# A change to a kernel

A Trainium2 kernel in Tile for eight cores. Each change is traced through the code before it is run; then its result is given, and at the end why.

## The inputs

From the reference program:

~~~python
D_MODEL = 1024
BATCH = 1
SEQ = 512
DEPTH = 1
D_CONV = 512
CONV_GROUPS = 8
CONV_WIDTH = 3
HG_HEADS = 4
HG_KD = 128
HG_VD = 128
D_HG = HG_HEADS * HG_KD
D_MIX = D_CONV + D_HG
D_IN = 3 * D_CONV + 4 * D_HG
CHUNK = 32
PEER_HEADS = 8
N_KEYS = 128
N_EXPERTS = N_KEYS * N_KEYS
D_QUERY = 256
HALF_Q = D_QUERY // 2
PEER_TOPK = 16
TOKEN_BLOCK = 128
EPS = 1e-6
kernel_name = "hymba_conv_hgrn2_peer_block"
_drawn_inputs = setup_float32
def setup_float32(seed: int = 0) -> dict:
    key = jax.random.key(0)
    ks = jax.random.split(key, 16)
    f32 = jnp.float32
    nrm = lambda k, shp: jax.random.normal(k, shp, f32)
    return {
        "x": nrm(ks[0], (BATCH, SEQ, D_MODEL)),
        "norm_mix": 1.0 + 0.02 * nrm(ks[1], (DEPTH, D_MODEL)),
        "w_in": nrm(ks[2], (DEPTH, D_MODEL, D_IN)) * D_MODEL ** -0.5,
        "conv_w": nrm(ks[3], (DEPTH, CONV_WIDTH, D_CONV)) * CONV_WIDTH ** -0.5,
        "conv_gain": 1.0 + 0.02 * nrm(ks[4], (DEPTH, D_CONV)),
        "hg_lb_logits": 0.1 * nrm(ks[5], (DEPTH + 1, D_HG)),
        "hg_gain": 1.0 + 0.02 * nrm(ks[6], (DEPTH, HG_VD)),
        "w_out": nrm(ks[7], (DEPTH, D_MIX, D_MODEL)) * D_MIX ** -0.5,
        "norm_ffn": 1.0 + 0.02 * nrm(ks[8], (DEPTH, D_MODEL)),
        "peer_wq": nrm(ks[9], (DEPTH, D_MODEL, PEER_HEADS * D_QUERY)) * D_MODEL ** -0.5,
        "peer_keys": nrm(ks[10], (DEPTH, PEER_HEADS, 2, N_KEYS, HALF_Q)) * HALF_Q ** -0.5,
        "peer_u": nrm(ks[11], (DEPTH, N_EXPERTS, D_MODEL)) * D_MODEL ** -0.5,
        "peer_v": nrm(ks[12], (DEPTH, N_EXPERTS, D_MODEL)) * PEER_HEADS ** -0.5,
        "norm_f": 1.0 + 0.02 * nrm(ks[13], (D_MODEL,)),
    }
def setup_float32(seed=0):
    import zlib
    import numpy as np
    out = dict(_drawn_inputs(seed))
    spreads = {}
    factors = {'conv_gain': 8.456,
     'hg_lb_logits': 5.408,
     'hg_gain': 12.493,
     'norm_ffn': 8.644,
     'norm_f': 7.547}
    for name, (base, spread) in spreads.items():
        noise = np.random.default_rng([zlib.crc32(name.encode()), seed]).standard_normal(out[name].shape)
        drawn = base * np.exp(spread * noise) if base else spread * noise
        out[name] = __import__('jax').numpy.asarray(drawn.astype(out[name].dtype))
    for name, factor in factors.items():
        out[name] = (out[name] * factor).astype(out[name].dtype)
    return out
def setup_inputs():
    return {k: jnp.asarray(v).astype(jnp.bfloat16) for k, v in setup_float32(0).items()}
~~~

## The kernel

This version passes the check below.

~~~python
import math
from contextlib import ExitStack
from concourse import mybir
import concourse.bass as bass
BF = mybir.dt.bfloat16
F32 = mybir.dt.float32
U32 = mybir.dt.uint32
U16 = mybir.dt.uint16
U8 = mybir.dt.uint8
AF = mybir.ActivationFunctionType
OP = mybir.AluOpType
EPS = 1e-6
G8 = [list(range(8))]
ALL = ("core_a", "core_b", "hbm")
def input_shard_spec():
    return {
        "conv_w": (None, None, ALL),
        "conv_gain": (None, ALL),
        "hg_lb_logits": (None, ("core_a", "core_b")),
        "hg_gain": (None, "hbm"),
        "peer_wq": (None, None, ALL),
        "peer_keys": (None, ALL, None, None, None),
        "peer_u": (None, ALL, None),
        "peer_v": (None, ALL, None),
    }
NB = 1
TB = 512 // NB
TO = 64 // NB
ND = 128 // TO
DW = 1024 // ND
NJ = DW // 128
NT = TB // 128
NC = TB // 32
GB = 4 // NB
CB = [(0, 1, 16), (1, 1, 8), (2, 2, 5), (4, 4, 3), (8, 8, 1)]
NCAND = sum(na * nb for _, na, nb in CB)
def kernel(tc, ins, outs):
    nc = tc.nc
    with ExitStack() as st:
        body(st, tc, nc, ins, outs)
def body(st, tc, nc, ins, outs):
    cst = st.enter_context(tc.sbuf_pool(name="cst", bufs=1))
    wk = st.enter_context(tc.sbuf_pool(name="wk", bufs=1))
    mstack = ExitStack()
    mp = mstack.enter_context(tc.sbuf_pool(name="mp", bufs=1))
    ps = st.enter_context(tc.psum_pool(name="ps", bufs=1))
    dr = st.enter_context(tc.tile_pool(name="dr", bufs=1, space=bass.MemoryType.DRAM))
    def bank(name, k, dt=F32):
        return ps.tile([128, 512 if dt == F32 else 1024], dt, name=name, tag=f"k{k}", bufs=1)
    def after(later, *earlier):
        for e in earlier:
            tc.add_manual_dep(later.ins, e.ins.name, mybir.DependencyInfo(mybir.DependencyClass.NoSync, mybir.DependencyReason.DATA), reason="order")
        return later
    class InOrder:
        def __init__(self, eng):
            self.eng, self.last = eng, None
        def __getattr__(self, name):
            fn = getattr(self.eng, name)
            def call(*a, **k):
                got = fn(*a, **k)
                if self.last is not None:
                    after(got, self.last)
                self.last = got
                return got
            return call
    ve, ac, pe = InOrder(nc.vector), InOrder(nc.scalar), InOrder(nc.tensor)
    prm = cst.tile([24, 128], BF, name="prm")
    ve.memset(prm[:], 0.0)
    ac.preload_act_table_set("sigmoid_and_others")
    def coll(o, i, op=None, stream=None, **kw):
        red = "reduce" in kw
        with tc.collective(replica_groups=G8, shared_outs=[o], shared_ins=[i] if red else [], sems=1, stream=stream) as cc:
            if red:
                kw["op"] = op
            inc = cc.remote_dma_broadcast_einops(o, i, remote_sem=cc.sems[0], **kw)
            cc.wait_inc(cc.sems[0], inc, acquire=[o], acquire_for_writing=[i] if red else [])
    x_in = ins["x"][0]
    xt = mp.tile([128, 4, 1024], BF, name="xt")
    for t in range(4):
        nc.sync.dma_start(out=xt[:, t], in_=x_in[t * 128:(t + 1) * 128, :])
    nc.sync.dma_start(out=prm[0:8, :], in_=ins["norm_mix"][0].rearrange("(a b) -> a b", b=128))
    nc.sync.dma_start(out=prm[8:16, :], in_=ins["norm_ffn"][0].rearrange("(a b) -> a b", b=128))
    pid = nc.sync.partition_id()
    hid = pid // 2
    wt = mp.tile([128, 8, 576], BF, name="wt")
    wr = ins["w_in"][0].rearrange("(k p) c -> p k c", p=128)
    for dst, off, n, idx in ((0, 2048, 128, hid), (256, 512, 64, pid), (320, 2560, 64, pid), (128, 1536, 128, hid),
                             (384, 0, 64, pid), (448, 3072, 64, pid), (512, 1024, 64, pid)):
        nc.sync.dma_start(out=wt[:, :, dst:dst + n], in_=wr[:, :, bass.ds(idx * n + off, n)])
    wq = mp.tile([128, 8, 256], BF, name="wq")
    nc.sync.dma_start(out=wq[:], in_=ins["peer_wq"][0].rearrange("(k p) c -> p k c", p=128))
    kys = mp.tile([128, 2, 128], BF, name="kys")
    nc.sync.dma_start(out=kys[:], in_=ins["peer_keys"][0, 0].rearrange("t n d -> n t d"))
    vs = wk.tile([128, 16, 1024], BF, name="vs")
    u_src = ins["peer_u"][0].rearrange("(i e) d -> e i d", e=128)
    v_src = ins["peer_v"][0].rearrange("(i e) d -> e i d", e=128)
    for c4 in range(2):
        nc.sync.dma_start(out=vs[:, c4 * 4:(c4 + 1) * 4], in_=u_src[:, c4 * 4:(c4 + 1) * 4])
    xown = mp.tile([128, DW], BF, name="xown")
    for d in range(ND):
        nc.sync.dma_start(out=xown[d * TO:(d + 1) * TO, :], in_=x_in[bass.ds(pid * TO, TO), d * DW:(d + 1) * DW])
    wo = mp.tile([128, 8, 1024], BF, name="wo")
    for hf in range(2):
        nc.sync.dma_start(out=wo[hf * 64:(hf + 1) * 64],
                          in_=ins["w_out"][0, hf * 512:(hf + 1) * 512].rearrange("(r p) d -> p r d", p=64))
    gf = cst.tile([64, 256], BF, name="gf")
    for h in range(2):
        nc.sync.dma_start(out=gf[h * 32:(h + 1) * 32], in_=ins["norm_f"].rearrange("(f h c) -> h f c", f=2, h=2)[h]
                          .unsqueeze(0).to_broadcast([16, 2, 256]))
    gp = InOrder(nc.gpsimd)
    idn = cst.tile([128, 128], BF, name="idn")
    gp.memset(idn[:], 0.0)
    gp.affine_select(idn[:], idn[:], pattern=[[-1, 128]], compare_op=OP.not_equal, fill=1.0, base=0, channel_multiplier=1)
    gp.dma_start(out=prm[20:22, :], in_=ins["hg_lb_logits"][:, :])
    gp.dma_start(out=prm[16:19, 0:64], in_=ins["conv_w"][0])
    gp.dma_start(out=prm[19:20, 0:64], in_=ins["conv_gain"][:, :])
    gp.dma_start(out=prm[22:23, 64:128], in_=ins["hg_gain"][:, :])
    mhalf = cst.tile([128, 4], F32, name="mhalf")
    gp.memset(mhalf[:], -0.5)
    qsc = cst.tile([128, 1], F32, name="qsc")
    gp.memset(qsc[:], -0.5 * math.log(128.0))
    epst = cst.tile([128, 1], F32, name="epst")
    gp.memset(epst[:], EPS)
    def late_constants():
        ones = cst.tile([128, 64], BF, name="ones")
        gp.memset(ones[:], 1.0)
        rmask = cst.tile([128, 16, 32], F32, name="rmask")
        gp.memset(rmask[:], 1.0)
        gp.memset(rmask[:, :, 0:1], 0.0)
        mask4 = cst.tile([128, 4], BF, name="mask4")
        gp.memset(mask4[:], 1.0)
        gp.affine_select(mask4[:], mask4[:], pattern=[[-32, 4]], compare_op=OP.is_ge, fill=0.0, base=0, channel_multiplier=1)
        gp.affine_select(mask4[:], mask4[:], pattern=[[32, 4]], compare_op=OP.is_ge, fill=0.0, base=31, channel_multiplier=-1)
        cmask = cst.tile([128, 128], BF, name="cmask")
        gp.memset(cmask[:], 1.0)
        gp.affine_select(cmask[:], cmask[:], pattern=[[1, 128]], compare_op=OP.is_ge, fill=0.0, base=0, channel_multiplier=-1)
        for j in range(1, 4):
            gp.affine_select(cmask[:, j * 32:(j + 1) * 32], cmask[:, j * 32:(j + 1) * 32], pattern=[[0, 32]],
                             compare_op=OP.is_ge, fill=0.0, base=-32 * j, channel_multiplier=1)
        pairm = cst.tile([128, ND, TO], F32, name="pairm")
        gp.memset(pairm[:], 0.0)
        for k in range(ND):
            gp.affine_select(pairm[:], pairm[:], pattern=[[0, ND], [-1, TO]], compare_op=OP.not_equal, fill=1.0,
                             base=-TO * k, channel_multiplier=1)
        pair8 = cst.tile([64, 2, 16, 2], F32, name="pair8")
        gp.memset(pair8[:], 0.0)
        for h in range(2):
            for f in range(2):
                gp.affine_select(pair8[:], pair8[:], pattern=[[0, 2], [-2, 16], [0, 2]], compare_op=OP.not_equal, fill=1.0,
                                 base=-32 * h - f, channel_multiplier=1)
        return ones, rmask, mask4, cmask, pairm, pair8
    ht = mp.tile([128, 8, TB], BF, name="ht")
    ss = mp.tile([128, NT], F32, name="ss")
    rs = mp.tile([128, NT], F32, name="rs")
    def sumsq(t, lo, hi, eng, acc):
        junk = mp.tile([128, 1024], BF, name="junk", bufs=2)
        if eng is ac:
            ac.activation(junk[:, lo:hi], xt[:, t, lo:hi], AF.Square, accum_out=acc)
        else:
            ve.scalar_tensor_tensor(junk[:, lo:hi], xt[:, t, lo:hi], 1.0, xt[:, t, lo:hi], op0=OP.mult, op1=OP.mult, accum_out=acc)
    sumsq(0, 0, 1024, ac, ss[:, 0:1])
    sumsq(1, 0, 1024, ve, ss[:, 1:2])
    ve.tensor_scalar(rs[:, 0:2], ss[:, 0:2], 1.0 / 1024, EPS, op0=OP.mult, op1=OP.add)
    gp.tensor_tensor(rs[:, 0:2], rs[:, 0:2], mhalf[:, 0:2], op=OP.pow)
    sumsq(2, 0, 1024, ac, ss[:, 2:3])
    sumsq(3, 0, 1024, ve, ss[:, 3:4])
    ac.activation(xt[:, 0], xt[:, 0], AF.Copy, scale=rs[:, 0:1])
    ve.tensor_scalar(xt[:, 1], xt[:, 1], rs[:, 1:2], None, op0=OP.mult)
    ve.tensor_scalar(rs[:, 2:4], ss[:, 2:4], 1.0 / 1024, EPS, op0=OP.mult, op1=OP.add)
    gp.tensor_tensor(rs[:, 2:4], rs[:, 2:4], mhalf[:, 0:2], op=OP.pow)
    tps = [bank("tp", k2, BF) for k2 in range(4)]
    def x_transposes(ts):
        for k2 in range(4):
            for kk in range(2):
                for t in ts:
                    o0 = kk * 512 + t * 128
                    k = k2 * 2 + kk
                    pe.transpose(tps[k2][:, o0:o0 + 128], xt[:, t, k * 128:(k + 1) * 128], idn[:])
    x_transposes((1,))
    x_transposes((0,))
    ve.tensor_scalar(xt[:, 2], xt[:, 2], rs[:, 2:3], None, op0=OP.mult)
    ve.tensor_scalar(xt[:, 3], xt[:, 3], rs[:, 3:4], None, op0=OP.mult)
    pp = bank("pp", 7, BF)
    pe.transpose(pp[:, 0:24], prm[:], idn[0:24, 0:24])
    prc = cst.tile([128, 24], F32, name="prc")
    ve.tensor_copy(prc[:], pp[:, 0:24])
    lbd = cst.tile([128, 3], F32, name="lbd")
    ve.tensor_sub(lbd[:, 1:2], prc[:, 20:21], prc[:, 21:22])
    ac.activation(lbd[:, 0:1], lbd[:, 1:2], AF.Sigmoid)
    x_transposes((2, 3))
    ones, rmask, mask4, cmask, pairm, pair8 = late_constants()
    dg = cst.tile([64, 3, 64], BF, name="dg")
    for j in range(3):
        gp.tensor_scalar(dg[:, j], idn[0:64, 0:64], prc[0:64, 16 + j:17 + j], None, op0=OP.mult)
    for k in (0, 2, 1, 3, 4, 6, 5, 7):
        src = tps[k // 2][:, k % 2 * 512:(k % 2 + 1) * 512]
        if k in (2, 3, 6):
            ac.activation(ht[:, k], src, AF.Copy, scale=prc[:, k:k + 1])
        else:
            ve.tensor_scalar(ht[:, k], src, prc[:, k:k + 1], None, op0=OP.mult)
    ve.tensor_scalar(lbd[:, 1:2], lbd[:, 0:1], -1.0, 1.0, op0=OP.mult, op1=OP.add)
    ve.tensor_scalar(lbd[:, 2:3], lbd[:, 0:1], -1.0, None, op0=OP.add)
    mh = wk.tile([128, 8, 256], BF, name="mh")
    wqT = mp.tile([128, 2, 8, 128], BF, name="wqT")
    kyT = mp.tile([128, 2, 128], BF, name="kyT")
    def evac(eng, out, in_):
        if eng is ac:
            ac.activation(out, in_, AF.Copy)
        else:
            ve.tensor_copy(out, in_)
    tqs = {}
    def wq_turn(p, k_):
        tqs[p] = bank("tq", k_, BF)
        for k in range(8):
            pe.transpose(tqs[p][:, k * 128:(k + 1) * 128], wq[:, k, p * 128:(p + 1) * 128], idn[:])
    def wq_keep(p, eng):
        evac(eng, wqT[:, p].rearrange("p a b -> p (a b)"), tqs[p][:])
    def prep_ky(k_, eng):
        tp = bank("tky", k_, BF)
        for p in range(2):
            pe.transpose(tp[:, p * 128:(p + 1) * 128], kys[:, p], idn[:])
        evac(eng, kyT[:].rearrange("p a b -> p (a b)"), tp[:, 0:256])
    pms = {}
    def mh_mul(k, k_):
        pm = pms[k] = bank("pm", k_)
        for kk in range(2):
            for p in range(2):
                o0 = kk * 256 + p * 128
                pe.matmul(pm[:, o0:o0 + 128], lhsT=wqT[:, p, k + kk], rhs=kyT[:, p], start=True, stop=True)
    def mh_keep(k, eng):
        evac(eng, mh[:, k:k + 2].rearrange("p a b -> p (a b)"), pms[k][:])
    ut = wk.tile([128, 16, 8, 128], BF, name="ut")
    hold = []
    tus = {}
    def u_turn(i, k_):
        tus[i] = bank("tu", k_, BF)
        for k in range(8):
            pe.transpose(tus[i][:, k * 128:(k + 1) * 128], vs[:, i, k * 128:(k + 1) * 128], idn[:])
    def u_keep(i, eng):
        evac(eng, ut[:, i].rearrange("p a b -> p (a b)"), tus[i][:])
    def proj_part(p, c0, m, k0, k1):
        for k in range(k0, k1):
            pe.matmul(p[0:m, 0:TB], lhsT=wt[:, k, c0:c0 + m], rhs=ht[:, k], start=(k == 0), stop=(k == 7))
    def proj(c0, m, name, tag):
        p = bank(name, tag)
        for k in range(8):
            pe.matmul(p[0:m, 0:TB], lhsT=wt[:, k, c0:c0 + m], rhs=ht[:, k], start=(k == 0), stop=(k == 7))
        return p
    pf = proj(0, 128, "pf", 4)
    sf = mp.tile([128, TB], F32, name="sf")
    ac.activation(sf[:], pf[:, 0:TB], AF.Sigmoid)
    ac.preload_act_table_set("natural_log_exp_and_others")
    kh = mp.tile([128, TB], F32, name="kh")
    ve.tensor_scalar(kh[:], sf[:], lbd[:, 2:3], lbd[:, 1:2], op0=OP.mult, op1=OP.add)
    lf = mp.tile([128, TB], F32, name="lf")
    ac.activation(lf[:], sf[:], AF.Ln, bias=lbd[:, 0:1], scale=lbd[:, 1:2])
    phv = proj(256, 128, "phv", 7)
    vT = mp.tile([128, TB], BF, name="vT")
    ve.tensor_copy(vT[:], phv[:, 0:TB])
    gc = mp.tile([128, TB], F32, name="gc")
    ve.tensor_tensor_scan(gc[:], rmask[:].rearrange("p a b -> p (a b)")[:, 0:TB], lf[:], 0.0, op0=OP.mult, op1=OP.add)
    pq = bank("pq", 5)
    proj_part(pq, 128, 128, 0, 4)
    tv = bank("tv", 0, BF)
    for t in range(NT):
        pe.transpose(tv[:, t * 64:(t + 1) * 64], vT[64:128, t * 128:(t + 1) * 128], idn[64:128, 64:128])
    proj_part(pq, 128, 128, 4, 8)
    vn = mp.tile([128, NT, 64], BF, name="vn")
    ac.activation(vn[:].rearrange("p a b -> p (a b)"), tv[:, 0:NT * 64], AF.Copy)
    em = mp.tile([128, TB], F32, name="em")
    ac.activation(em[:], gc[:], AF.Exp, scale=-1.0)
    eg = mp.tile([128, TB], F32, name="eg")
    ac.activation(eg[:], gc[:], AF.Exp, bias=qsc[:])
    ac.preload_act_table_set("silu_and_others")
    vb = mp.tile([128, NT, 4, 64], BF, name="vb")
    dec = mp.tile([128, 32, NC], F32, name="dec")
    gp.memset(dec[:, :, 0:1], 0.0)
    pay = mp.tile([128, 8, 2, TO], BF, name="pay")
    gp.memset(pay[0:64, :, 1], 0.0)
    for t in range(NT):
        (ve if t < 2 else gp).tensor_tensor(vb[:, t], vn[:, t].unsqueeze(1).to_broadcast([128, 4, 64]),
                                            mask4[:].unsqueeze(2).to_broadcast([128, 4, 64]), op=OP.mult)
    gp.tensor_scalar(dec[:, :, 1:NC], eg[:].rearrange("p (n c) -> p n c", c=32)[:, 0:NC - 1, 31:32]
                     .rearrange("p n o -> p o n").to_broadcast([128, 32, NC - 1]), 128.0 ** 0.5, None, op0=OP.mult)
    kd = mp.tile([128, TB], BF, name="kd")
    ve.tensor_mul(kd[:], kh[:], em[:])
    pcg = bank("pcg", 6)
    proj_part(pcg, 384, 128, 0, 5)
    tk = bank("tk", 1, BF)
    for t in range(NT):
        pe.transpose(tk[:, t * 128:(t + 1) * 128], kd[:, t * 128:(t + 1) * 128], idn[:])
    proj_part(pcg, 384, 128, 5, 8)
    kn = mp.tile([128, NT, 128], BF, name="kn")
    ve.tensor_copy(kn[:].rearrange("p a b -> p (a b)"), tk[:, 0:TB])
    sst = mp.tile([128, 64, NC], BF, name="sst")
    kvp, kvs = [], []
    for v2 in range(2):
        kv = bank("kv", 2 + v2)
        kvs.append(kv[:, 0:32 * NC].rearrange("p (v n) -> p n v", n=NC))
        ve.memset(kvs[v2][:, 0], 0.0)
        kvp.append(kv)
    for v2 in range(2):
        for t in range(NT):
            n = 4 if t < NT - 1 else 3
            pe.matmul(kvs[v2][:, 1 + 4 * t:1 + 4 * t + n], lhsT=kn[:, t], rhs=vb[:, t, 0:n, v2 * 32:(v2 + 1) * 32],
                      start=True, stop=True, skip_group_check=True)
    pb = bank("pb", 0)
    proj_part(pb, 512, 64, 0, 8)
    bb = mp.tile([64, TB], F32, name="bb")
    sq = mp.tile([128, TB], F32, name="sq")
    ac.activation(sq[:], pq[:, 0:TB], AF.Silu)
    def state_scan(v2):
        ve.tensor_tensor_scan(sst[:, v2 * 32:(v2 + 1) * 32].rearrange("p v n -> p (v n)"), kvp[v2][:, 0:32 * NC],
                              dec[:].rearrange("p a b -> p (a b)"), 0.0, op0=OP.add, op1=OP.mult)
    uu = mp.tile([64, TB + 2], BF, name="uu")
    ve.memset(uu[:, 0:2], 0.0)
    ve.tensor_mul(uu[:, 2:], vT[0:64], pcg[0:64, 0:TB])
    sg = mp.tile([128, TB], F32, name="sg")
    ac.activation(sg[64:128], pcg[64:128, 0:TB], AF.Silu)
    ac.preload_act_table_set("natural_log_exp_and_others")
    qd = mp.tile([128, TB], BF, name="qd")
    ve.tensor_mul(qd[:], sq[:], eg[:])
    state_scan(0)
    pa = bank("pa", 4)
    for t in range(NT):
        pe.matmul(pa[:, t * 128:(t + 1) * 128], lhsT=kd[:, t * 128:(t + 1) * 128],
                  rhs=qd[:, t * 128:(t + 1) * 128], start=True, stop=True)
    state_scan(1)
    at = mp.tile([128, NT, 128], BF, name="at")
    ve.tensor_tensor(at[:], pa[:, 0:TB].rearrange("p (a b) -> p a b", b=128),
                     cmask[:].unsqueeze(1).to_broadcast([128, NT, 128]), op=OP.mult)
    pc = bank("pc", 7)
    for j in range(3):
        pe.matmul(pc[0:64, 0:TB], lhsT=dg[:, j], rhs=uu[:, j:j + TB], start=(j == 0), stop=(j == 2))
    ac.activation(bb[:], pb[0:64, 0:TB], AF.Copy)
    yy = mp.tile([64, TB], F32, name="yy")
    ve.tensor_mul(yy[:], bb[:], pc[0:64, 0:TB])
    po = bank("po", 5)
    for n in range(NC):
        pe.matmul(po[64:128, n * 32:(n + 1) * 32], lhsT=sst[:, :, n], rhs=qd[:, n * 32:(n + 1) * 32],
                  start=(n == 0), stop=False, skip_group_check=True)
    y2 = mp.tile([64, TB], BF, name="y2")
    ac.activation(y2[:], yy[:], AF.Square)
    psy = bank("psy", 6)
    pe.matmul(psy[0:64, 0:TB], lhsT=ones[0:64], rhs=y2[:], start=True, stop=True)
    for t in range(NT):
        pe.matmul(po[64:128, t * 128:(t + 1) * 128], lhsT=vn[:, t], rhs=at[:, t], start=False, stop=(t == NT - 1),
                  skip_group_check=True)
    ry = mp.tile([64, TB], F32, name="ry")
    ac.activation(ry[:], psy[0:64, 0:TB], AF.Ln, bias=epst[0:64], scale=1.0 / 64)
    o2 = mp.tile([128, TB], BF, name="o2")
    ac.activation(o2[64:128], po[64:128, 0:TB], AF.Square)
    ac.activation(ry[:], ry[:], AF.Exp, scale=-0.5)
    pss = bank("pss", 2)
    pe.matmul(pss[64:128, 0:TB], lhsT=ones[64:128], rhs=o2[64:128], start=True, stop=True)
    ve.scalar_tensor_tensor(pay[64:128, :, 0], po[64:128, 0:TB].rearrange("p (s t) -> p s t", s=8), prc[64:128, 22:23],
                            sg[64:128].rearrange("p (s t) -> p s t", s=8), op0=OP.mult, op1=OP.mult)
    ac.activation(pay[64:128, :, 1], pss[64:128, 0:TB].rearrange("p (s t) -> p s t", s=8), AF.Copy)
    ve.scalar_tensor_tensor(pay[0:64, :, 0], yy[:].rearrange("p (s t) -> p s t", s=8), prc[0:64, 19:20],
                            ry[:].rearrange("p (s t) -> p s t", s=8), op0=OP.mult, op1=OP.mult)
    mr = mp.tile([128, 8, 2, TO], BF, name="mr")
    coll(mr[:].rearrange("p r c t -> p r (c t)"), pay[:].rearrange("p s c t -> p s (c t)"), stream="a", rearrange="R p S f -> S p R f")
    u_turn(0, 3)
    u_turn(1, 4)
    wq_turn(0, 1)
    wq_turn(1, 0)
    for i, k_ in ((2, 2), (3, 6), (4, 7)):
        u_turn(i, k_)
    u_keep(0, ac)
    wq_keep(0, ve)
    wq_keep(1, ve)
    u_keep(1, ac)
    s2 = mp.tile([128, 4, TO], F32, name="s2")
    mv = mr[64:128].rearrange("p (h e) c t -> p h e c t", e=2)
    ve.tensor_add(s2[64:128], mv[:, :, 0, 1], mv[:, :, 1, 1])
    ac.activation(s2[64:128], s2[64:128], AF.Ln, bias=epst[64:128], scale=1.0 / 128)
    ac.activation(s2[64:128], s2[64:128], AF.Exp, scale=-0.5)
    prep_ky(1, ve)
    mx = mp.tile([128, 8, TO], BF, name="mx")
    gp.tensor_copy(vs[:].rearrange("p (c i) d -> p c i d", i=4)[:, 2:4, 0, 0:1], mr[:, 0:2, 0, 0:1])
    for c4 in range(2, 4):
        nc.sync.dma_start(out=vs[:, c4 * 4:(c4 + 1) * 4], in_=u_src[:, c4 * 4:(c4 + 1) * 4])
    gp.tensor_copy(mx[0:64], mr[0:64, :, 0])
    for e in range(2):
        ve.tensor_mul(mx[64:128].rearrange("p (h e) t -> p h e t", e=2)[:, :, e], mv[:, :, e, 0], s2[64:128])
    u_turn(5, 3)
    mh_mul(0, 0)
    mh_mul(2, 1)
    u_keep(2, ve)
    u_keep(5, ac)
    mh_keep(0, ac)
    u_keep(3, ve)
    u_keep(4, ve)
    px = bank("px", 5)
    for r in range(8):
        for d in range(ND):
            pe.matmul(px[d * TO:(d + 1) * TO, 0:DW], lhsT=mx[:, r], rhs=wo[:, r, d * DW:(d + 1) * DW],
                      start=(r == 0), stop=(r == 7))
    u_turn(6, 2)
    u_turn(7, 6)
    x1 = mp.tile([128, DW], F32, name="x1")
    s1 = mp.tile([128, 2], F32, name="s1")
    junk = mp.tile([128, 1024], BF, name="junk", bufs=2)
    hv2 = [slice(z * (DW // 2), (z + 1) * (DW // 2)) for z in range(2)]
    for z in range(2):
        ve.tensor_add(x1[:, hv2[z]], xown[:, hv2[z]], px[:, hv2[z]])
        ac.activation(junk[:, hv2[z]], x1[:, hv2[z]], AF.Square, accum_out=s1[:, z:z + 1])
    pr = bank("pr", 5)
    for z in range(2):
        pe.matmul(pr[:, 0:1], lhsT=pairm[:].rearrange("p a b -> p (a b)"), rhs=s1[:, z:z + 1], start=(z == 0), stop=(z == 1))
    u_turn(8, 7)
    mh_keep(2, ve)
    u_keep(6, ve)
    r1 = mp.tile([128, 1], F32, name="r1")
    ac.activation(r1[:], pr[:, 0:1], AF.Ln, bias=epst[:], scale=1.0 / 1024)
    ac.activation(r1[:], r1[:], AF.Exp, scale=-0.5)
    ac.preload_act_table_set("gelu_and_others")
    h2 = mp.tile([128, DW], BF, name="h2")
    KS = [[d * NJ + 2 * z + j for d in range(ND) for j in range(2)] for z in range(2)]
    hx = []
    for z in range(2):
        ve.tensor_scalar(h2[:, hv2[z]], x1[:, hv2[z]], r1[:], None, op0=OP.mult)
        pt = bank("pt", 3 + z, BF)
        for j in range(2):
            pe.transpose(pt[:, j * 128:(j + 1) * 128], h2[:, (2 * z + j) * 128:(2 * z + j + 1) * 128], idn[:])
        hx.append(pt)
    hap = []
    for z in range(2):
        hs = mp.tile([128, 4, TO], BF, name=f"hs{z}")
        for d in range(1):
            ve.tensor_tensor(hs[:].rearrange("p (d j) t -> p j d t", j=2),
                             hx[z][:, 0:256].rearrange("p (j d t) -> p j d t", d=ND, j=2),
                             prc[:, 8:16].rearrange("p (d z j) -> p z j d", z=2, j=2)[:, z].unsqueeze(3).to_broadcast([128, 2, ND, TO]),
                             op=OP.mult)
        hz = wk.tile([128, 8, 4, TO], BF, name=f"ha{z}")
        coll(hz[:].rearrange("p r k t -> p r (k t)"), hs[:].rearrange("p k t -> p (k t)"), stream=f"b{z}", repeat="R p f -> S p R f")
        hap.append(hz)
    xd = dr.tile([TO, 1024], F32, name="xd")
    for d in range(ND):
        nc.sync.dma_start(out=xd[:, d * DW:(d + 1) * DW], in_=x1[d * TO:(d + 1) * TO, :])
    xf = wk.tile([64, GB, 256], F32, name="xf")
    for h in range(2):
        nc.sync.dma_start(out=xf[h * 32:(h + 1) * 32], in_=xd[:].rearrange("(g t) (f h c) -> h (t f) g c", g=GB, f=2, h=2)[h])
    u_turn(9, 2)
    u_turn(10, 0)
    u_turn(11, 1)
    u_keep(7, ac)
    u_keep(8, ve)
    mh_mul(4, 6)
    mh_mul(6, 7)
    u_keep(9, ve)
    u_keep(10, ve)
    u_keep(11, ac)
    mh_keep(4, ve)
    mh_keep(6, ac)
    mstack.close()
    w2 = st.enter_context(tc.sbuf_pool(name="w2", bufs=2, reuse_waits="tile"))
    iox = w2.tile([128, 128, 16], BF, name="iox", bufs=1)
    gp.iota(iox[:], [[1, 128], [0, 16]], base=0, channel_multiplier=0, allow_small_or_imprecise_dtypes=True)
    R = [dict() for _ in range(GB)]
    def score(g):
        sc = bank("sc", (0, 3, 6, 2)[g])
        hg = w2.tile([128, 2, 4, 8, 16], BF, name="hg", bufs=4)
        for z in range(2):
            (ve if g < 2 else gp).tensor_copy(hg[:, z], hap[z][:, :, :, g * 16:(g + 1) * 16].rearrange("p r k t -> p k r t"))
        for z in range(2):
            for n in range(4):
                pe.matmul(sc[:, 0:256], lhsT=hg[:, z, n].rearrange("p r t -> p (r t)"), rhs=mh[:, KS[z][n]],
                          start=(z == 0 and n == 0), stop=(z == 1 and n == 3))
        R[g]["sc"] = sc
    def route1(g):
        sc = R[g]["sc"]
        tv = w2.tile([128, 2, 16], F32, name="tv")
        ti = w2.tile([128, 2, 16], U32, name="ti")
        sc2 = w2.tile([128, 2, 128], F32, name="sc2")
        tf = w2.tile([128, 2, 16], F32, name="tf")
        cd = w2.tile([128, NCAND], F32, name="cd")
        code = w2.tile([128, NCAND, 2], U16, name="code")
        m16 = w2.tile([128, 16], F32, name="m16")
        cd2 = w2.tile([128, NCAND], F32, name="cd2")
        nm = w2.tile([128, 1], F32, name="nm")
        th = w2.tile([128, NCAND], F32, name="th")
        R[g].update(cd=cd, code=code, m16=m16, th=th, nm=nm)
        s = [sc[:, p * 128:(p + 1) * 128] for p in range(2)]
        for p in range(2):
            yield ve.max(tv[:, p, 0:8], s[p])
        for p in range(2):
            yield ve.match_replace(sc2[:, p], tv[:, p, 0:8], s[p], -3e38)
            yield ve.max_index(ti[:, p, 0:8], tv[:, p, 0:8], s[p])
        for p in range(2):
            yield ve.max(tv[:, p, 8:16], sc2[:, p])
        o0 = 0
        for a0, na, nb in CB:
            n = na * nb
            shp = [128, na, nb]
            ca = tv[:, 0, a0:a0 + na].unsqueeze(2).to_broadcast(shp)
            cb_ = tv[:, 1, 0:nb].unsqueeze(1).to_broadcast(shp)
            yield ve.tensor_tensor(cd[:, o0:o0 + n].rearrange("p (a b) -> p a b", b=nb), ca, cb_, op=OP.add)
            o0 += n
        yield ve.max_index(ti[:, 0, 8:16], tv[:, 0, 8:16], sc2[:, 0])
        yield ve.max(m16[:, 0:8], cd[:])
        yield ve.max_index(ti[:, 1, 8:16], tv[:, 1, 8:16], sc2[:, 1])
        yield ve.tensor_scalar(nm[:], m16[:, 0:1], -0.5, None, op0=OP.mult)
        yield ve.match_replace(cd2[:], m16[:, 0:8], cd[:], -3e38)
        yield ve.tensor_scalar(tf[:, 0], ti[:, 0], 256.0, None, op0=OP.mult)
        yield ve.tensor_copy(tf[:, 1], ti[:, 1])
        yield ve.max(m16[:, 8:16], cd2[:])
        o0 = 0
        for a0, na, nb in CB:
            n = na * nb
            shp = [128, na, nb]
            ia = tf[:, 0, a0:a0 + na].unsqueeze(2).to_broadcast(shp)
            ib = tf[:, 1, 0:nb].unsqueeze(1).to_broadcast(shp)
            yield ve.tensor_tensor(code[:, o0:o0 + n, 0].rearrange("p (a b) -> p a b", b=nb), ia, ib, op=OP.add)
            o0 += n
    def route_tanh(g):
        ac.activation(R[g]["th"][:], R[g]["cd"][:], AF.Tanh, bias=R[g]["nm"][:], scale=0.5)
    def route2(g):
        cd, code, m16, th = (R[g][n] for n in ("cd", "code", "m16", "th"))
        dn = w2.tile([128, NCAND], F32, name="dn")
        zz = w2.tile([128, 1], F32, name="zz")
        sel = w2.tile([128, 16], F32, name="sel")
        cf2 = w2.tile([128, NCAND], F32, name="cf2")
        lst = w2.tile([128, 3, 16], BF, name="lst")
        R[g]["lst"] = lst
        yield ve.tensor_scalar(dn[:], th[:], -1.0, 1.0, op0=OP.mult, op1=OP.add)
        yield ve.reciprocal(dn[:], dn[:])
        yield ve.scalar_tensor_tensor(th[:], th[:], 1.0, dn[:], op0=OP.add, op1=OP.mult)
        yield ve.scalar_tensor_tensor(code[:, :, 1].bitcast(BF), cd[:], m16[:, 15:16], th[:], op0=OP.is_ge, op1=OP.mult, accum_out=zz[:])
        cf = code[:].rearrange("p a b -> p (a b)").bitcast(F32)
        yield ve.max(sel[:, 0:8], cf)
        yield ve.reciprocal(zz[:], zz[:])
        yield ve.match_replace(cf2[:], sel[:, 0:8], cf, 0.0)
        yield ve.max(sel[:, 8:16], cf2[:])
        sb8 = sel[:].bitcast(U8).rearrange("p (k c) -> p k c", c=4)
        yield ve.tensor_copy(lst[:, 0], sb8[:, :, 1])
        yield ve.tensor_copy(lst[:, 1], sb8[:, :, 0])
        yield ve.tensor_scalar(lst[:, 2], sel[:].bitcast(BF).rearrange("p (k c) -> p k c", c=2)[:, :, 1], zz[:], None, op0=OP.mult)
    def weave(*gens):
        gens = list(gens)
        while gens:
            gens = [x for x in gens if next(x, None) is not None]
    def send_list(g):
        lst = R[g]["lst"]
        tp = bank("tl", 1, BF)
        for c in range(3):
            pe.transpose(tp[0:16, c * 128:(c + 1) * 128], lst[:, c], idn[:])
        ls = w2.tile([16, 8, 3, 16], BF, name="ls")
        ac.activation(ls[:].rearrange("k s c t -> k c s t"), tp[0:16, 0:384].rearrange("k (c s t) -> k c s t", c=3, s=8), AF.Copy)
        lr = w2.tile([128, 3, 16], BF, name="lr")
        coll(lr[:].rearrange("p c t -> p (c t)"), ls[:].rearrange("k s c t -> k s (c t)"), stream="l", rearrange="R k S f -> S (R k) f")
        R[g]["lr"] = lr
    def route3(g):
        lr = R[g]["lr"]
        e1 = w2.tile([128, 128, 16], BF, name="e1")
        e2 = w2.tile([128, 128, 16], BF, name="e2")
        shp = [128, 128, 16]
        ve.tensor_tensor(e2[:], iox[:], lr[:, 1].unsqueeze(1).to_broadcast(shp), op=OP.is_equal)
        ve.tensor_tensor(e1[:], iox[:], lr[:, 0].unsqueeze(1).to_broadcast(shp), op=OP.is_equal)
        (nc.gpsimd if g < 2 else ve).tensor_tensor(e1[:], e1[:], lr[:, 2].unsqueeze(1).to_broadcast(shp), op=OP.mult)
        R[g]["e"] = (e1, e2)
    def weights(g, t4):
        e1, e2 = R[g]["e"]
        if t4 == 0:
            R[g]["wtl"] = w2.tile([128, 8, 16, 16], BF, name="wtl")
        wtl = R[g]["wtl"]
        pw = bank("pw", 3 if t4 % 2 else 0)
        for tt in range(4):
            t = t4 * 4 + tt
            pe.matmul(pw[:, tt * 128:(tt + 1) * 128], lhsT=e2[:, :, t], rhs=e1[:, :, t], start=True, stop=True)
        ac.activation(wtl[:].rearrange("p s i t -> p (s i) t")[:, :, t4 * 4:(t4 + 1) * 4].rearrange("p i t -> p t i"),
                      pw[:].rearrange("p (t i) -> p t i", t=4), AF.Copy)
        if t4 < 3:
            return
        wr_ = w2.tile([128, 8, 16, 16], BF, name="wr_", bufs=4)
        coll(wr_[:].rearrange("p r i t -> p r (i t)"), wtl[:].rearrange("p s i t -> p s (i t)"), stream="w", rearrange="R p S f -> S p R f")
        R[g]["w"] = wr_
    ag = w2.tile([128, 16, TB], BF, name="ag", bufs=1)
    def upart(i, z):
        if z == 0:
            pus[i] = bank("pu", 7 if i == 2 else (5, 4)[i % 2])
        for n in range(4):
            pe.matmul(pus[i][:, 0:TB].rearrange("p (g r t) -> p g r t", g=GB, r=8), lhsT=ut[:, i, KS[z][n]],
                      rhs=hap[z][:, :, n].rearrange("p r (g t) -> p g r t", g=GB), start=(z == 0 and n == 0),
                      stop=(z == 1 and n == 3))
        if z == 1:
            ac.activation(ag[:, i], pus[i][:, 0:TB], AF.Gelu)
    pus = {}
    def upass(i):
        upart(i, 0)
        upart(i, 1)
    def weigh(g, lo, hi):
        if lo == 0:
            R[g]["wv"] = w2.tile([128, 16, 8, 16], BF, name="wv")
        ve.tensor_tensor(R[g]["wv"][:, lo:hi], ag[:, lo:hi, g * 128:(g + 1) * 128].rearrange("p i (r t) -> p i r t", r=8),
                         R[g]["w"][:, :, lo:hi].rearrange("p r i t -> p i r t"), op=OP.mult)
    def vpass(g, h, middle=None):
        wv = R[g]["wv"]
        if h == 0:
            R[g]["yb"] = w2.tile([128, 1024], BF, name="yb")
            R[g]["yr"] = w2.tile([64, 256], BF, name="yr")
        yb, yr = R[g]["yb"], R[g]["yr"]
        def product(py, cols, n):
            for i in range(16):
                pe.matmul(py, lhsT=wv[:, i].rearrange("p r t -> p (r t)"),
                          rhs=vs[:, i].rearrange("p (f h c) -> p h f c", f=2, h=2)[:, h, cols], start=(i == 0), stop=(i == 15))
                if i == n and middle:
                    middle()
        if g == GB - 1 and h == 1:
            for f in range(2):
                py = bank("py", (7, 3)[f])
                product(py[:, 0:256], f, 99)
                evac(ac if f == 0 else ve, yb[:, 512 + f * 256:768 + f * 256], py[:, 0:256])
                if f == 0 and middle:
                    middle()
        else:
            py = bank("py", 6 + h)
            product(py[:].rearrange("p (f c) -> p f c", f=2), slice(0, 2), 5)
            evac(ac if h == 0 else ve, yb[:, h * 512:(h + 1) * 512], py[:])
        coll(yr[h * 32:(h + 1) * 32], yb[:, h * 512:(h + 1) * 512], op=OP.add, stream=f"r{h}",
             reduce="R (S p) (f c) -> S (p f) c", sizes={"S": 8, "f": 2})
    def final(g):
        xo = w2.tile([64, 256], F32, name="xo")
        jk = w2.tile([64, 256], F32, name="jk")
        sx = w2.tile([64, 1], F32, name="sx")
        for h in range(2):
            z = slice(h * 32, (h + 1) * 32)
            ve.tensor_add(xo[z], xf[z, g], R[g]["yr"][z])
            ve.scalar_tensor_tensor(jk[z], xo[z], 1.0, xo[z], op0=OP.mult, op1=OP.mult, accum_out=sx[z])
        pr = bank("pr", 1)
        pe.matmul(pr[0:64, 0:1], lhsT=pair8[:].rearrange("p a b c -> p (a b c)"), rhs=sx[:], start=True, stop=True)
        rx = w2.tile([64, 1], F32, name="rx")
        ac.activation(rx[:], pr[0:64, 0:1], AF.Ln, bias=epst[0:64], scale=1.0 / 1024)
        ac.activation(rx[:], rx[:], AF.Exp, scale=-0.5)
        of = w2.tile([64, 256], BF, name="of")
        ve.scalar_tensor_tensor(of[:], xo[:], rx[:], gf[:], op0=OP.mult, op1=OP.mult)
        oa = w2.tile([64, 8, 256], BF, name="oa")
        coll(oa[:], of[:], stream=f"g{g % 2}", repeat="R p f -> S p R f")
        for h in range(2):
            dst = outs[0][0].rearrange("(r j t) (f h c) -> j h (t f) r c", r=8, j=GB, f=2, h=2)[g, h]
            (nc.sync if h == 0 else nc.scalar).dma_start(out=dst, in_=oa[h * 32:(h + 1) * 32])
    u = iter(range(16))
    def us(n):
        for _ in range(n):
            upass(next(u))
    first = [next(u) for _ in range(3)]
    for i in first:
        upart(i, 0)
    ve.tensor_copy(vs[:].rearrange("p (c i) d -> p c i d", i=4)[:, 0:3, 0, 0:1], hap[1][:, 0, 0:3, 0:1])
    score(0)
    score(1)
    for i in first:
        upart(i, 1)
    u_turn(12, 1)
    u_keep(12, ac)
    for c4 in range(3):
        nc.sync.dma_start(out=vs[:, c4 * 4:(c4 + 1) * 4], in_=v_src[:, c4 * 4:(c4 + 1) * 4])
    weave(route1(0), route1(1))
    score(2)
    score(3)
    u_turn(13, 7)
    u_keep(13, ac)
    us(1)
    u_turn(14, 1)
    u_keep(14, ac)
    us(1)
    u_turn(15, 7)
    u_keep(15, ac)
    nc.sync.dma_start(out=vs[:, 12:16], in_=v_src[:, 12:16])
    route_tanh(0)
    route_tanh(1)
    weave(route2(0), route2(1))
    us(1)
    send_list(0)
    send_list(1)
    weave(route1(2), route1(3))
    us(3)
    route_tanh(2)
    route_tanh(3)
    route3(0)
    us(1)
    weave(route2(2), route2(3))
    us(1)
    send_list(2)
    send_list(3)
    route3(1)
    us(1)
    route3(2)
    weights(0, 0); weights(0, 1); us(1); weights(0, 2); weights(0, 3); us(1)
    route3(3)
    weights(1, 0); weights(1, 1); us(1); weights(1, 2); weights(1, 3)
    weigh(0, 0, 8)
    us(1)
    weights(2, 0); weights(2, 1)
    weigh(0, 8, 16)
    weights(2, 2); weights(2, 3)
    ac.preload_act_table_set("natural_log_exp_and_others")
    for g in range(GB):
        vpass(g, 0, (lambda: weights(3, 0) or weights(3, 1)) if g == 0 else None)
        if g == 0:
            weights(3, 2)
            weights(3, 3)
            weigh(1, 0, 16)
        vpass(g, 1, (lambda: final(g - 1)) if g else None)
        if g < 2:
            weigh(g + 2, 0, 16)
    final(GB - 1)
~~~

## The check

Each version is built for the chip and then run in the instruction-level simulator with its race detector on. The run must end, and the outputs must be finite and agree with the reference within bounds. A version can fail by a data race, a semaphore race, a deadlock, NaN or inf, wrong values, a read of memory that it has not written, or a refusal by the build. The simulator fills memory that was never written with NaN and refuses most reads of bytes that still belong to an earlier tile. Tile gives a tile its slot at its first write; tiles of one tag take their slots in the order in which the code first writes them, while other ready work may be reordered; a deadlock over slots is found when the kernel is built.

## Change 1, to the kernel above

~~~diff
--- before.py
+++ after.py
@@ -360,10 +360,10 @@
                             ry[:].rearrange("p (s t) -> p s t", s=8), op0=OP.mult, op1=OP.mult)
     mr = mp.tile([128, 8, 2, TO], BF, name="mr")
     coll(mr[:].rearrange("p r c t -> p r (c t)"), pay[:].rearrange("p s c t -> p s (c t)"), stream="a", rearrange="R p S f -> S p R f")
+    wq_turn(0, 1)
+    wq_turn(1, 0)
     u_turn(0, 3)
     u_turn(1, 4)
-    wq_turn(0, 1)
-    wq_turn(1, 0)
     for i, k_ in ((2, 2), (3, 6), (4, 7)):
         u_turn(i, k_)
     u_keep(0, ac)
@@ -660,6 +660,9 @@
     score(3)
     u_turn(13, 7)
     u_keep(13, ac)
+    route_tanh(0)
+    route_tanh(1)
+    weave(route2(0), route2(1))
     us(1)
     u_turn(14, 1)
     u_keep(14, ac)
@@ -667,18 +670,14 @@
     u_turn(15, 7)
     u_keep(15, ac)
     nc.sync.dma_start(out=vs[:, 12:16], in_=v_src[:, 12:16])
-    route_tanh(0)
-    route_tanh(1)
-    weave(route2(0), route2(1))
-    us(1)
     send_list(0)
     send_list(1)
     weave(route1(2), route1(3))
-    us(3)
+    us(2)
     route_tanh(2)
     route_tanh(3)
     route3(0)
-    us(1)
+    us(2)
     weave(route2(2), route2(3))
     us(1)
     send_list(2)
~~~

### Trace

1. Hunks in order.
 - Hunk 1: `wq_turn(0, 1)` and `wq_turn(1, 0)` (banks 1 and 0) now come before `u_turn(0, 3)` and `u_turn(1, 4)` (banks 3 and 4).
 - Hunk 2: `route_tanh(0)`, `route_tanh(1)` and `weave(route2(0), route2(1))` move up to just after `u_keep(13, ac)`.
 - Hunk 3: those three lines leave their old place after the `vs[:, 12:16]` load, together with one `us(1)`; `us(3)` becomes `us(2)`; the `us(1)` after `route3(0)` becomes `us(2)`. This touches `u`, `pus`, `ag`, and banks 4 and 5.

2. Hunk 1: can the transposes reach a bank still being read? Bank 1 last held `tk`, read by `ve.tensor_copy(kn...)`; bank 0 held `pb`, read by `ac.activation(bb[:], pb[0:64...])`. Bank 3 held `kv` for `v2=1`, read by `state_scan(1)`, and bank 4 held `pa`, read by the `at` product. All four readers are traced before the first collective, and each `bank` call is a new tile of tag `k{k}` with `bufs=1`, so its first write waits for them. The consumers `u_keep(0, ac)`, `wq_keep(0, ve)`, `wq_keep(1, ve)`, `u_keep(1, ac)` stay after all four turns. The four banks are distinct, and `prep_ky(1, ve)` takes bank 1 only after `wq_keep(0, ve)`. The swap closes.

3. Hunk 2: are the operands of the moved routing ready? `route_tanh(0)` reads `cd` and `nm`, both written in `route1(0)`, woven earlier. `route2(0)` reads `cd`, `code`, `m16`, `th`. Column 0 of `code` comes from the end of `route1`; column 1 from the `scalar_tensor_tensor` in `route2` itself. Every name has its writer ahead.

4. Hunk 2: could the chained engines block in a circle? ACT now runs `u_keep(13)`, tanh 0, tanh 1, then the Gelu of row 3. VectorE runs `route1(0/1)`, then `route2(0/1)`, which need the tanh results. `route1(0/1)` needs only `score(0)` and `score(1)`, issued on PE earlier, with `hg` copies on `ve` before them. PE continues to `upart(3)` in bank 4, whose Gelu stands behind tanh in ACT; tanh needs nothing later. Tags `cd`, `code`, `m16`, `th`, `nm` have two slots each, and `route1(2)` and `route1(3)` still come after `route2(0/1)`. No cycle appears.

5. Hunk 2, neighbours: `u_turn(14, 1)` uses bank 1, emptied by `u_keep(14, ac)` before `send_list(0)` opens `tl` in bank 1. The order of those two is unchanged. Closed.

6. Hunk 3: do the `us` calls still consume `u = iter(range(16))`? Before the change, `first` takes rows 0, 1, 2. Then come 1 (after `u_keep(13)`: row 3), 1 (row 4), 1 (row 5), `us(3)` (6, 7, 8), 1 (9), 1 (10), 1 after `route3(1)` (11), two in the `weights(0, ...)` line (12, 13), one in the `weights(1, ...)` line (14), and one after `weigh(0, 0, 8)` (15). That is 16.

7. After the change: `first` 0, 1, 2; row 3; row 4; `us(2)` gives 5, 6; `us(2)` gives 7, 8; after `weave(route2(2), route2(3))` row 9; after `route3(1)` row 10; then 11, 12; then 13; and the final `us(1)` gives 14. The count is 3+1+1+2+2+1+1+2+1+1 = 15. Minus one, minus one, plus one is a net loss of one. `us` draws no more, and a leftover iterator item raises nothing.

8. Who else writes row 15 of `ag`? The only writer is `ac.activation(ag[:, i], pus[i][:, 0:TB], AF.Gelu)` in `upart`, reached through `upass` or the `first` loops. With i ending at 14, `ag[:, 15]` (512 bf16, 1024 bytes per partition) has no writer.

9. Who reads it? `weigh(0, 8, 16)` reads `ag[:, lo:hi, g * 128:(g + 1) * 128]`, rows 8 to 15, columns 0 to 127. Rows 8 to 14 are written by then; row 15 is not. `weigh(0, 0, 8)` is clean. Later `weigh(1, 0, 16)` and the rest repeat the read, and `vpass` would multiply row 15 of `wv` into the output.

10. What do those bytes hold? `ag` lies in `w2`, opened after `mstack.close()`, so they are either fresh NaN or bytes of an `mp` tile, for which a read is refused. The printed lines do not fix the address. Both cases are a read of unwritten memory, certain on every schedule.

11. Weighing: hunks 1 and 2 show no fault. The lost `upass(15)` is deterministic, and the first failing access is expected to be the read of `ag[:, 15]` in `weigh(0, 8, 16)`; NaN in the output is the next most likely label.

Verdict before the run: it reads memory that it has not written, or goes out of bounds (chance of passing: 3 in 100).

### Result

The version read memory that it had not written, or went out of bounds.

~~~text
concourse.bass_interp.WorkerFailure: Worker process crashed during simulation: 3 (exit code 1), 4 (exit code 1), 7 (exit code 1), 8 (exit code 1)
Worker 3 raised RuntimeError: Attempt to read data for sbuf tensor ag_691 (id: 77) accessed memory that's potentially conflicting with
- wq_128 (line 90, id: 9)
(The other workers' errors are in this exception's `raised`, and on stderr.)
~~~

## Trying a fix

Steps 7 to 10 found this fault: worker 3's refused read of `ag_691` (id 77) fits the row 15 that no `upass` writes, and `wq_128` (line 90, id 9) is likely the `mp` tile whose old bytes lie there. The repair has to supply the sixteenth row before `weigh(0, 8, 16)`.

~~~diff
--- before.py
+++ after.py
@@ -674,5 +674,5 @@
     send_list(1)
     weave(route1(2), route1(3))
-    us(2)
+    us(3)
     route_tanh(2)
     route_tanh(3)
~~~

The count becomes 3+1+1+3+2+1+1+2+1+1 = 16, so row 15 of `ag` is written by the `us(1)` after `weigh(0, 0, 8)`. Rows 5, 6 and 7 need only `ut` rows already kept, and banks 5 and 4 still alternate. No space is added. The remaining risk is a fault in the moved routing that the crash hid; the traced order gives no sign of one. Chance of passing: 94 in 100.

The patched version passed the check.

The run confirms that the sixteenth row was all the version lacked in the simulator; the patched version was not run on a chip. The patch cures the fault: `ag[:, 15]` gets its Gelu. It gives up the change's shorter `us(3)`, while `us(2)` after `route3(0)` stays. A `us(1)` before `send_list(0)` would also restore the count. No run tested either of the first two hunks alone.

## Why change 1 failed

Tile orders a read behind the writes that are traced before it; it supplies none that is missing. The only writer of `ag[:, i]` is the Gelu in `upart`, and `us` takes its rows from one shared iterator, so the sum of all draws decides which rows are written. Sixteen draws protected row 15 before the change. A chip would be harmed too (not run): the code would weigh row 15 with leftover bytes in place of Gelu values, and `vpass` multiplies that row into the output.

The trace in hindsight. The forecast was right. Steps 6 to 9 decided it, and their counts hold. Step 10 left open whether the bytes were fresh or an earlier tile's, since no address is printed; the message settles it as an `mp` tile's. The patched version keeps the order that step 4 traced, with the Gelu of row 3 behind the two tanh calls, and its pass bears that step out for the build and simulator. From `weave(route2(2), route2(3))` on, it draws the same rows at the same places as the kernel before the change.

To carry over. When calls that draw from a shared iterator are moved or resized, add up all draws before and after and compare them with the rows that later code reads.
